# A change to a kernel

A Trainium2 kernel in Tile. Each change is traced through the code before it is run; then its result is given, and at the end why.

## The inputs

From the reference program:

~~~python
D_MODEL = 1024
BATCH = 1
SEQ = 512
DEPTH = 2
BLOCK = 128
EPS = 1e-6
HEAD_DIM = 64
SB_HEADS = 8
SW_HEADS = 8
SW_KV_HEADS = 2
SW_GROUP = SW_HEADS // SW_KV_HEADS
WINDOW = 128
SB_WIDTH = SB_HEADS * HEAD_DIM
SW_Q_WIDTH = SW_HEADS * HEAD_DIM
SW_KV_WIDTH = SW_KV_HEADS * HEAD_DIM
EVEN_SPLITS = [SB_WIDTH, SB_WIDTH, SB_WIDTH, SW_Q_WIDTH, SW_KV_WIDTH, SW_KV_WIDTH]
EVEN_IN_WIDTH = sum(EVEN_SPLITS)
EVEN_OUT_WIDTH = SB_WIDTH + SW_Q_WIDTH
REL_BUCKETS = 32
REL_MAX_DIST = 128
MLA_HEADS = 16
MLA_NOPE_DIM = 64
MLA_ROPE_DIM = 32
MLA_V_DIM = 64
MLA_Q_RANK = 384
MLA_KV_RANK = 256
MLA_DOWN_WIDTH = MLA_Q_RANK + MLA_KV_RANK + MLA_ROPE_DIM
ROPE_THETA = 10000.0
FFN_HIDDEN = -(-8 * D_MODEL // (3 * 256)) * 256
N_EVEN = (DEPTH + 1) // 2
N_ODD = DEPTH // 2
F32 = jnp.float32
DEPTH_2 = 1
MIX_DIM = D_MODEL
RWKV_HEADS = 8
RWKV_HEAD_DIM = 64
RWKV_DIM = RWKV_HEADS * RWKV_HEAD_DIM
LORA_W = 64
LORA_A = 64
LORA_G = 128
DIFF_HEADS = 4
DIFF_HEAD_DIM = 64
Q_BLOCK = 128
def setup_inputs(seed=0):
    out = dict(first_inputs(seed))
    for name, value in second_inputs(seed + 1).items():
        if name != "x":
            out[name + "_2"] = value
    return out
def setup_inputs(seed=0):
    import zlib
    import numpy as np
    out = dict(_drawn_inputs(seed))
    spreads = {}
    factors = {'even_sinks': 2.958,
     'mla_q_norm': 8.0,
     'mla_kv_norm': 7.014,
     'k_k_2': 8.0,
     'ln_x_b_2': 5.959,
     'lambda_q1_2': 4.301,
     'lambda_k1_2': 4.157,
     'lambda_q2_2': 5.789,
     'conv_b_2': 3.486}
    for name, (base, spread) in spreads.items():
        noise = np.random.default_rng([zlib.crc32(name.encode()), seed]).standard_normal(out[name].shape)
        drawn = base * np.exp(spread * noise) if base else spread * noise
        out[name] = __import__('jax').numpy.asarray(drawn.astype(out[name].dtype))
    for name, factor in factors.items():
        out[name] = (out[name] * factor).astype(out[name].dtype)
    return out
~~~

## The kernel

This version passes the check below. Parts that the changes do not touch are left out, as marked.

~~~python
import math
from contextlib import ExitStack
import numpy as np
import concourse.bass as bass
import concourse.tile as tile
from concourse import mybir
F32 = mybir.dt.float32
F32R = mybir.dt.float32r
I32 = mybir.dt.int32
AF = mybir.ActivationFunctionType
ALU = mybir.AluOpType
AX = mybir.AxisListType
# ... lines 13 to 15 left out
D = 1024
NT = 8
FF = 2816
NF = 22
# ... lines 20 to 30 left out
class Edge:
    def __init__(self, net):
        self.net, self.qs = net, [[], []]
        self.sums = net.pb[3].tile([128, S], F32, tag="p", name="sums")
# ... lines 35 to 45 left out
    def norm(self, i):
        net, nc, tt = self.net, self.net.nc, slice(2 * i, 2 * i + 2)
        n = len(self.qs[i])
        for j, q in enumerate(self.qs[i]):
            for t in (2 * i, 2 * i + 1):
                nc.tensor.matmul(self.sums[:, t:t + 1], q[:, t * 128:t * 128 + 128], net.ones[:, 0:1],
                                 start=j == 0 and t == 2 * i, stop=j == n - 1, skip_group_check=True)
        v = net.sm.tile([128, 2], F32, tag="v4", name="v4", bufs=4)
        nc.vector.tensor_scalar(out=v, in0=self.sums[:, tt], scalar1=1.0 / D, scalar2=1e-6, op0=ALU.mult, op1=ALU.add)
        col = net.rsqrt(v, [128, 2], "r4", EDGE)
        nc.vector.tensor_tensor(out=self.dg[:, tt, :], in0=net.ident.unsqueeze(1).to_broadcast([128, 2, 128]),
                                in1=col.unsqueeze(2).to_broadcast([128, 2, 128]), op=ALU.mult)
    def spread(self, i):
        nc = self.net.nc
        ps = self.sums[:, 256:512]
        nc.tensor.matmul(ps, self.net.ones, self.dg[:, 2 * i:2 * i + 2, :].rearrange("p a b -> p (a b)"), start=True, stop=True)
        nc.scalar.copy(out=self.r[:, HALVES[i]], in_=ps)
class Net:
    def __init__(self, tc, A, stack, dbg=None):
# ... lines 65 to 69 left out
        self.xp = stack.enter_context(tc.tile_pool(name="xp", bufs=1))
        self.sm = stack.enter_context(tc.tile_pool(name="sm", bufs=2))
        self.wk = stack.enter_context(tc.tile_pool(name="wk", bufs=2))
# ... lines 73 to 82 left out
    def gap(self, stack, name, at, to, side="left"):
        n = (to - at) % 128 // 4
        if n:
            p_ = stack.enter_context(self.tc.tile_pool(name=name, bufs=1, side=side))
# ... lines 87 to 98 left out
    def trig(self):
        nc = self.nc
        pos = self.xp.tile([128, S], I32, tag="xh0", name="posi")
# ... lines 102 to 108 left out
        v.tensor_scalar(out=a, in0=a, scalar1=self.col("freq"), scalar2=None, op0=ALU.mult)
# ... lines 110 to 120 left out
        v.tensor_scalar(out=n, in0=n, scalar1=self.col("rot_b"), scalar2=self.col("rot_c"), op0=ALU.mult, op1=ALU.add)
        yield
        v.scalar_tensor_tensor(out=a, in0=a, scalar=self.col("rot_a"), in1=n, op0=ALU.mult, op1=ALU.add)
# ... lines 124 to 127 left out
    def col(self, name, k=0, n=1):
        o = CV[name] + k
        return self.cv[:, o:o + n]
# ... lines 131 to 133 left out
    def pool(self, stack, name, bufs=1, space=None):
        kw = {"reuse_waits": "tile"} if space is None else {"space": space}
        return stack.enter_context(self.tc.tile_pool(name=name, bufs=bufs, **kw))
    def chunk(self, ap, eng=None, raw=None, parts=None):
# ... lines 138 to 141 left out
        hi, lo = parts or [self.wp.tile([128, 1024], F32R, tag=n_, name=n_, bufs=2) for n_ in ("whi", "wlo")]
# ... lines 143 to 202 left out
    def bcast(self, psp, col, name, tag="r"):
        nc = self.nc
        dg = self.sm.tile([128, 4, 128], F32, tag="dg", name="dg", bufs=1)
        nc.vector.tensor_tensor(out=dg, in0=self.ident.unsqueeze(1).to_broadcast([128, 4, 128]),
                                in1=col.unsqueeze(2).to_broadcast([128, 4, 128]), op=ALU.mult)
# ... lines 208 to 215 left out
    def rms(self, psp, dim, eps, name, tag="r"):
# ... lines 217 to 222 left out
        col = self.rsqrt(v, [128, 4], "r4", FAST[0])
        return col, self.bcast(psp, col, name, tag)
    def xsplit(self, gname, tag="x"):
        xh = [self.xp.tile([128, S], F32R, tag=f"{tag}h{k}", name=f"xh{k}") for k in range(NT)]
        xl = [self.xp.tile([128, S], F32R, tag=f"{tag}l{k}", name=f"xl{k}") for k in range(NT)]
        for k in range(NT):
            self.prep(k, self.x[k], self.col(gname, k), xh[k], xl[k])
        return xh, xl
    def even_attn(self):
        nc, A = self.nc, self.A
        with ExitStack() as st:
# ... lines 234 to 246 left out
            col, rbc = self.rms(pa, D, 1e-6, "rbc", "a")
            va = pp.tile([128, 4, 512], F32, name="va")
            vb = pp.tile([128, 4, 128], F32, name="vb")
            pss = [p_.tile([128, S], F32, tag=n_, name="psv") for p_, n_ in ((pz, "s"), (pz, "s"), (pz, "s"), (pg, "g"))]
            self.dense_tok(pss, [A["w_va"][c] for c in range(4)], 512, xh, xl, self.early)
            for t in range(4):
                nc.scalar.activation(out=va[:, t, :], in_=pss[t], func=AF.Copy, scale=col[:, t:t + 1])
# ... lines 254 to 266 left out
            def keys(wap, pool, tag):
# ... lines 268 to 276 left out
            def qk(p):
                q = queries(A["w_qka"][2 * p], 0.125, "a")
                return list(zip(q, keys(A["w_qka"][2 * p + 1], w2, "a")))
# ... lines 280 to 297 left out
            nc.vector.tensor_scalar(out=self.nsink, in0=self.col("sink", 0, 8), scalar1=-1.0, scalar2=None, op0=ALU.mult)
            x = qk(0)
            sb_pair(0, x)
            kb = keys(A["w_kb"][0], pp, "b")
# ... lines 302 to 311 left out
            xs, ys, late = {}, {0: y}, [read]
            for o_ in ORD.split():
# ... lines 314 to 316 left out
                elif o_[0] == "q":
                    ys[p] = queries(A["w_qb"][p], -0.125, "b")
                elif o_[0] == "b":
                    sb_pair(p, xs[p], o_[2:])
                else:
                    if late:
                        late.pop()(self.mark)
# ... lines 324 to 329 left out
    def sb_head(self, qk, tri, v, po, pz, w2):
# ... lines 331 to 333 left out
        (qq, ql), (kk, kh) = qk
        later = []
        for kb in (3, 2, 1, 0):
# ... lines 337 to 340 left out
            mm(z, kh[:, c], ql[:, kb * 128:], start=False, stop=True, skip_group_check=True)
# ... lines 342 to 344 left out
            if kb == 2:
                self.mark = at.ins
# ... lines 347 to 362 left out
            for o, n2, parts2, ones2 in later:
                for part in parts2:
                    mm(z[:, n - n2:n], ones2, part, start=False, stop=True, skip_group_check=True)
            later.append((kb, n, parts, ws[1]))
# ... lines 367 to 372 left out
    def sw_bias(self, pp, w2, pa):
# ... lines 374 to 391 left out
        def read(mark):
            with self.tc.issue_after(mark):
                nc.scalar.dma_start(out=bias, in_=dv[:, :, 0:256])
        return bias, read
    def sw_head(self, h, q, k, vb, o, bias, pa, pb, w2):
# ... lines 397 to 413 left out
        nc.scalar.activation(out=st[:, 8:12], in_=st[:, 0:4], func=AF.Exp, bias=self.col("sink", h))
# ... lines 415 to 434 left out
    def project_out(self, banks, w, oh, ol, cut):
        v_, g_ = self.nc.vector, self.nc.gpsimd
# ... lines 437 to 443 left out
        with right, self.tc.tile_pool(name="po", bufs=1, side="right") as pw, self.tc.manual_schedule(engines={mybir.EngineType.PE}):
            n, ws, jobs = 1024 - 128 * cut, [], []
# ... lines 446 to 449 left out
            for i, c in enumerate(HALVES):
                for m in range(8):
                    p_, n_ = banks[(8 * i + m) % len(banks)]
                    ps = p_.tile([128, S], F32, tag=n_, name="pso")[:, 0:256]
                    if not i:
                        ws.append([pw.tile([128, n], F32R, name=f"w{j}{m}") for j in "hl"])
                        self.chunk(self.A[w][m][:, cut * 128:], g_ if m in PJL else None, None, ws[m])
                    jobs.append((m, ps))
# ... lines 458 to 460 left out
                    for m_, ps in jobs:
# ... lines 462 to 464 left out
                    jobs = []
# ... lines 466 to 470 left out
    def mla_attn(self):
        nc, A = self.nc, self.A
        with ExitStack() as st:
# ... lines 474 to 478 left out
            col, rbc = self.rms(pr, D, 1e-6, "rbc")
# ... lines 480 to 487 left out
            kh, kl = [[[pp.tile([128, S], F32R, name=f"k{n}{e}{i}") for i in range(2)] for e in range(2)] for n in "hl"]
            tab = [pp.tile([128, S], F32, name=f"tab{e}") for e in range(2)]
            def down(m):
                p_, n_ = next(places)
                ps = p_.tile([128, S], F32, tag=n_, name="psd")
# ... lines 493 to 495 left out
            def latent(ms, base, gname, dim, name):
                for i, m in enumerate(ms):
# ... lines 498 to 500 left out
                    self.prep(i, c, self.col(gname, i), ch[base + i], cl[base + i])
# ... lines 502 to 526 left out
            for i in range(2):
                nc.scalar.copy(out=ke[0][i][64:128], in_=psr[64:128])
                nc.scalar.copy(out=ke[1][i][0:64], in_=psr[0:64])
                for e in range(2):
                    r = slice(64 - 64 * e, 128 - 64 * e)
                    self.split(kh[e][i][r], kl[e][i][r], ke[e][i][r], nc.gpsimd)
            oh, ol = [[self.xp.tile([128, S], F32R, tag=f"x{n}{k}", name=f"o{n}{k}") for k in range(8)] for n in "hl"]
            kw = None
            for p in range(8):
# ... lines 536 to 541 left out
                kt = [(ke[e][p % 2], kh[e][p % 2], kl[e][p % 2]) for e in range(2)]
# ... lines 543 to 628 left out
    def ffn(self, i, edge):
        nc, A = self.nc, self.A
        v_, s_ = nc.vector, nc.scalar
        wg, wd = A[f"w_gu{i}"], A[f"w_dn{i}"]
        NP = NF // 2
        ET = mybir.EngineType
        with ExitStack() as st:
# ... lines 636 to 638 left out
            pw = st.enter_context(self.tc.tile_pool(name="ffr", bufs=1, side="right"))
            pg = self.banks(*FFB[i])
            place = lambda n: pp.tile([128, 4, 256], F32R if n != "y" else F32, tag="a", name=n, bufs=8)
            own = [(pp, f"t{j}") for j in range(12)] + [(self.xp, f"x{n}{k}") for k in range(8) for n in "hl"]
            own = iter(own + own[8:12])
            two = lambda t: t.rearrange("p (a b) -> p a b", a=2)
            def piece():
                p_, tag = next(own)
# ... lines 647 to 649 left out
            def scaled(q):
                c = HALVES[q // 2]
                for k in range(4):
                    kk = k + 4 * (q % 2)
                    v_.scalar_tensor_tensor(out=y[q][:, k, :], in0=self.x[kk][:, c], scalar=self.col(f"ffn_norm{i}", kk),
# ... lines 655 to 659 left out
            def term(n, x, z):
                t[n] = place("y")
                v_.tensor_sub(out=t[n], in0=x(), in1=z())
                T[n] = self.parts4(t[n], piece)
# ... lines 664 to 666 left out
            def load(b, p, tag=None):
                if p < NP:
# ... lines 669 to 683 left out
            def later(n, fn):
                due.setdefault(now[0] + n, []).append(fn)
            def bank(name):
                return pg.tile([128, S], F32, name=name)
            def pre_c(p):
                sm[p] = pw.tile([128, 1024], F32, tag="s", name="s", bufs=1)
                v_.tensor_add(out=sm[p], in0=raw[2, p], in1=raw[3, p])
# ... lines 691 to 716 left out
            def gated(out, gate, up):
                s_.activation(out=out, in_=gate, func=AF.Silu)
                later(1, lambda: v_.tensor_tensor(out=out, in0=out, in1=up, op=ALU.mult))
            def hidden(p):
                if p < NP - 1:
                    done[p] = place("ah"), place("al")
                else:
                    done[p] = [pw.tile([128, 4, 256], F32R, tag=f"r{b}", name="a", bufs=2) for b in (2, 3)]
                h, l = done[p]
                s_.copy(out=h[:, 0, :], in_=hq[p])
                s_.copy(out=h[:, 1:4, :], in_=hr[p])
                v_.tensor_sub(out=l[:, 0, :], in0=hq[p], in1=f(h[:, 0, :]))
                v_.tensor_sub(out=l[:, 1:4, :], in0=hr[p], in1=f(h[:, 1:4, :]))
            def first(p):
                hq[p] = w2.tile([128, 256], F32, tag="hq", name="hq", bufs=3)
                gated(hq[p], p1[p][:, 0:256], p1[p][:, 256:512])
            def others(p):
                hr[p] = w2.tile([128, 3, 256], F32, tag="hr", name="hr", bufs=1)
                gated(hr[p], cs[p][:, :, 0, :], cs[p][:, :, 1, :])
            def each(n):
                if n == 0:
                    hq[0] = w2.tile([128, 256], F32, tag="hq", name="hq", bufs=3)
                elif 0 not in hr:
                    hr[0] = w2.tile([128, 3, 256], F32, tag="hr", name="hr", bufs=1)
                gated(hr[0][:, n - 1, :] if n else hq[0], quads[n][:, 0:256], quads[n][:, 256:512])
            def run(job, p):
                if job == "q":
                    _, n, q, start = p
                    if start:
                        quads[n] = bank("c")
                    mm(quads[n], (job, p), q, start)
# ... lines 748 to 754 stand in the diff
                    s1[p] = w2.tile([128, S], F32, tag="s1", name="s1", bufs=3)
                    s_.copy(out=s1[p], in_=p1[p])
                elif job == "b":
                    mm(p1[p], (job, p), "B21", False)
                    later(1, lambda: first(p))
                elif job == "c":
                    pb[p] = bank("pb")
                    mm(pb[p], (job, p), "T1", True)
                    m5[p] = self.sm.tile([128, S], F32, tag="rq", name="m5", bufs=1)
                    s_.copy(out=m5[p], in_=pb[p])
                    later(1, lambda: v_.tensor_tensor(out=m5[p], in0=m5[p], in1=s1[p], op=ALU.add))
                elif job == "d":
                    pa[p] = bank("pa")
                    mm(pa[p], (job, p), "T2", True)
                    u[p] = w2.tile([128, S], F32, tag="u", name="u", bufs=1)
                    v_.tensor_tensor(out=u[p], in0=s1[p], in1=pa[p], op=ALU.add)
                elif job == "e":
                    mm(pb[p], (job, p), "B22", False)
                    cs[p] = w2.tile([128, 3, 2, 256], F32, tag="c", name="c", bufs=1)
                    v_.tensor_tensor(out=cs[p][:, 0], in0=two(u[p]), in1=two(pb[p]), op=ALU.add)
                elif job == "f":
                    mm(pa[p], (job, p), "T3", False)
                    v_.tensor_tensor(out=cs[p][:, 2], in0=two(m5[p]), in1=two(pa[p]), op=ALU.add)
# ... lines 778 to 784 stand in the diff
                        others(p)
                        later(2, lambda: hidden(p))
                else:
                    r, m, x0, x1 = p
                    ps = bank("pd")
                    wh, wl = ws.pop((job, p))
                    flat = lambda t, e: t[:, 2 * e:2 * e + 2, :].rearrange("p a b -> p (a b)")
                    for x in range(x0, x1):
                        for e in range(2):
                            c = slice(256 * (x - x0) + 128 * e, 256 * (x - x0) + 128 * e + 128)
                            self.mm3(ps, wh[:, c], wl[:, c], flat(done[x][0], e), flat(done[x][1], e),
                                     x == x0 and e == 0, x == x1 - 1 and e == 1)
                    v_.tensor_tensor(out=self.x[m], in0=self.x[m], in1=ps, op=ALU.add)
            q = lambda b, n, t, start: ("q", (b, n, t, start))
            jobs = [q("A11", 0, "B11", True), q("A21", 2, "B11", True), ("a", 1), ("a", 2),
                    q("A12", 0, "B21", False), q("A22", 2, "B21", False), ("b", 1), ("b", 2),
                    q("A11", 1, "B12", True), q("A21", 3, "B12", True), q("A12", 1, "B22", False), q("A22", 3, "B22", False)]
            rounds = [(r, min(r + ROUND, NP)) for r in range(0, NP, ROUND)]
# ... lines 803 to 809 stand in the diff
                    if j == "D":
                        jobs.append(next(D))
                    elif j != "G":
                        jobs.append((j, p))
                    elif p > 1:
                        jobs.append(("g", p - 1))
            jobs.append(("g", NP - 1))
            jobs += list(D)
            down, dq, nd = {}, [(n, j) for n, j in enumerate(jobs) if j[0] == "D"], [0]
            split_at = {}
            def loads(n):
                while nd[0] < len(dq) and dq[nd[0]][0] <= n + 7 and (nd[0] < 3 or dq[nd[0] - 3][1] in split_at):
                    r, m, x0, x1 = dq[nd[0]][1][1]
# ... lines 823 to 833 stand in the diff
                    if j == "e":
# ... lines 835 to 842 stand in the diff
                raw[key or (b, p)] = r
                nc.sync.dma_start(out=r, in_=wg[p, b])
            fetch = {0: [lambda: block(1, 2, None, 3)], 1: [lambda: block(0, 0, None, 3, "A11")],
                     2: [lambda: load(0, 1), lambda: block(2, 0, None, 3, "A21"), lambda: load(2, 1), lambda: load(3, 1)],
                     5: [lambda: load(3, 2)], 9: [lambda: load(1, 1)], 10: [lambda: load(2, 2)]}
            with self.tc.manual_schedule(engines={ET.PE, ET.DVE, ET.Activation, ET.SP}):
                with self.tc.high_priority(HP):
                    block(0, 0, None, 3, "A11")
                    block(2, 0, None, 3, "A21")
                    block(0, 1, None, 3)
                    block(0, 2, 0, 1)
                    block(1, 0, 1, 1, "A12")
                    block(3, 0, 2, 2, "A22")
                    block(1, 1, 3, 2)
                    for n in range(2):
                        ahead(n)
                    quadrant("B11", 0)
                    quadrant("B21", 1)
                for n, (j, p) in enumerate(jobs):
                    now[0] = n
                    for fn in due.pop(n, []):
# ... lines 864 to 875 stand in the diff
                        for _ in range(2):
                            next(trig, None)
                        if p[1] == 6 and (not i or FAST[1]):
                            for _ in trig:
                                pass
                            self.tables()
                for n in sorted(due):
                    for fn in due[n]:
                        fn()
    def squares(self, k, src, c=slice(0, S), tag="acc"):
        nc = self.nc
        if k == 0:
            if c.start == 0:
                self.acc = self.sm.tile([128, S], F32, tag=tag, name="acc", bufs=1)
            nc.scalar.activation(out=self.acc[:, c], in_=src[:, c], func=AF.Square)
        else:
            t = self.wk.tile([128, S], F32, tag="sqt", name="sqt")[:, c]
            nc.scalar.activation(out=t, in_=src[:, c], func=AF.Square)
            return nc.gpsimd.tensor_add(out=self.acc[:, c], in0=self.acc[:, c], in1=t)
    def bridge(self, psp):
        nc = self.nc
        gg = self.sm.tile([128, 8], F32, name="gg", bufs=1)
        nc.vector.tensor_tensor(out=gg, in0=self.col("final_norm", 0, 8), in1=self.col("ln_pre", 0, 8), op=ALU.mult)
        xh = [self.xp.tile([128, S], F32R, tag=f"xh{k}", name=f"xh{k}") for k in range(NT)]
        xl = [self.xp.tile([128, S], F32R, tag=f"xl{k}", name=f"xl{k}") for k in range(NT)]
        acc2 = self.sm.tile([128, S], F32, tag="rq", name="acc2", bufs=1)
        for k in range(NT):
            self.prep(k, self.x[k], gg[:, k:k + 1], xh[k], xl[k])
            gf = self.col("final_norm", k)
# ... lines 905 to 923 left out
        def keep(ks):
            pin = self.tc.keep_in_program_order
            if ks[0] == 0:
                got["b"] = self.bcast(psp, got["rf"], "rkv")
                self.hsp = self.A["scratch"].tile([NT, 128, S], F32, tag="hsp", name="hsp", bufs=1)
            for k in ks:
                pin(nc.vector.scalar_tensor_tensor(out=self.x[k], in0=self.x[k], scalar=self.col("final_norm", k), in1=got["b"], op0=ALU.mult, op1=ALU.mult))
                if k:
                    pin(nc.scalar.dma_start(out=self.hsp[k - 1], in_=self.x[k - 1]))
            if k == 7:
                pin(nc.scalar.dma_start(out=self.hsp[7], in_=self.x[7]))
        return xh, xl, norms, keep
# ... lines 936 to 951 left out
    def block2_attn(self):
        nc, A = self.nc, self.A
        v_, g_, s_, t_ = nc.vector, nc.gpsimd, nc.scalar, nc.tensor
        with ExitStack() as st:
# ... lines 956 to 961 left out
            xh, xl, norms, keep = self.bridge(pr)
            c8 = pp.tile([128, 64], F32, name="c8")
            omm, oka, hw0, ha0 = c8[:, 0:14], c8[:, 14:18], c8[:, 18:22], c8[:, 22:26]
            v_.tensor_scalar(out=omm, in0=self.col("mu", 0, 14), scalar1=-1.0, scalar2=1.0, op0=ALU.mult, op1=ALU.add)
            v_.tensor_scalar(out=oka, in0=self.col("k_a", 0, 4), scalar1=-1.0, scalar2=1.0, op0=ALU.mult, op1=ALU.add)
            v_.tensor_scalar(out=hw0, in0=self.col("w_decay0", 0, 4), scalar1=0.5, scalar2=None, op0=ALU.mult)
            v_.tensor_scalar(out=ha0, in0=self.col("w_iclr0", 0, 4), scalar1=0.5, scalar2=None, op0=ALU.mult)
            sel2 = self.col("headsel", 0, 2)
            rks = c8[:, 32:40]
            for t in range(4):
                v_.tensor_scalar(out=rks[:, 2 * t:2 * t + 2], in0=sel2, scalar1=self.col("r_k", t), scalar2=None, op0=ALU.mult)
# ... lines 973 to 981 left out
            for i in range(2):
                g_.memset(pb[i][:, 0:1], 0.0)
                g_.memset(e2[i][:, :, 0:1], 1.0)
# ... lines 985 to 992 left out
            def bank(name="psr"):
                p_, n_ = banks[npb[0] % 4]
                npb[0] += 1
                return p_.tile([128, S], F32, tag=n_, name=name)
# ... lines 997 to 1000 left out
            def shift(m, out, ps):
# ... lines 1002 to 1004 left out
                v_.scalar_tensor_tensor(out=out, in0=b[:, 0:S], scalar=self.col("mu", m), in1=out, op0=ALU.mult, op1=ALU.add)
# ... lines 1006 to 1008 left out
            def decays(t):
                d = T[t]
                sw = d["sw"] = w2.tile([128, S], F32, tag="sw", name="sw")
                aa = d["aa"] = w2.tile([128, S], F32, tag="aa", name="aa")
                tc_ = slice(t * 128, t * 128 + 128)
                ps = pc.tile([128, S], F32, tag="c", name="psw")
                t_.matmul(ps, lora[0:64, tc_], wa[0:64], start=True, stop=True)
                self.sigmoid(sw, ps, hw0[:, t:t + 1])
                ps = pc.tile([128, S], F32, tag="c", name="psa")
                t_.matmul(ps, lora[64:128, tc_], wa[64:128], start=True, stop=True)
                self.sigmoid(aa, ps, ha0[:, t:t + 1])
                v_.tensor_tensor_scan(out=sw, data0=smask, data1=sw, initial=0.0, op0=ALU.mult, op1=ALU.add)
                E2 = d["E2"] = e2[t % 2]
                s_.activation(out=E2[:, :, 1:65], in_=sw.rearrange("p (c t) -> p c t", t=64), func=AF.Exp, scale=-DECAY)
                s_.activation(out=sw, in_=sw, func=AF.Exp, scale=DECAY)
                v_.tensor_copy(out=dcs[:, t, :], in_=E2[:, :, 64])
            def project(t, name, m, mid=None, bufs=2):
                T[t][name] = w2.tile([128, S], F32, tag=name, name=name, bufs=bufs)
                shifted(m + t, T[t][name], g_ if name in WP else None, mid)
            def norm1(t):
                d = T[t]
                kk = d["kk"] = w2.tile([128, S], F32, tag="kk", name="kk")
                s_.activation(out=kk, in_=d["k"], func=AF.Square, scale=self.col("k_k", t))
                pn = py.tile([128, S], F32, tag="y", name="pn")
                for b in range(4):
                    t_.matmul(pn[:, 2 * b:2 * b + 2], kk[:, b * 128:b * 128 + 128], sel2, start=True, stop=True)
                n2 = self.sm.tile([128, 8], F32, tag="n2", name="n2")
                v_.tensor_scalar(out=n2, in0=pn[:, 0:8], scalar1=1e-24, scalar2=None, op0=ALU.max)
                rn = self.rsqrt(n2, [128, 8], "rn")
                rnb = d["rnb"] = self.wk.tile([128, 4, 2, 64], F32, tag="sqt", name="rnb")
                s_.copy(out=rnb, in_=rn.rearrange("p (b e) -> p b e", e=2).unsqueeze(3).to_broadcast([128, 4, 2, 64]))
            def norm2(t):
                d = T[t]
                k, kk, aa, sw, r, E2 = (d[n_] for n_ in ("k", "kk", "aa", "sw", "r", "E2"))
                pn = py.tile([128, S], F32, tag="y", name="pnb")
                for b in range(4):
                    t_.matmul(pn[:, b * 128:b * 128 + 128], d["rnb"][:, b].rearrange("p e f -> p (e f)"), self.ident, start=True, stop=True)
                v_.scalar_tensor_tensor(out=kk, in0=k, scalar=self.col("k_k", t), in1=pn, op0=ALU.mult, op1=ALU.mult)
                art = ar[t].rearrange("p (c x) k -> p c (x k)", x=2)
# ... lines 1048 to 1060 stand in the diff
                bh = d["bh"] = w2.tile([128, 4, 2, 64], F32, tag="aa", name="bh")
                kh = d["kh"] = w2.tile([128, 4, 2, 64], F32, tag="kk", name="kh")
                dc = dcs[:, t, :].rearrange("p (c x) -> p c x", x=2).unsqueeze(3).to_broadcast([128, 4, 2, 64])
                B4 = B.rearrange("p c (x y) -> p c x y", y=64)
                for x in range(2):
                    g_.tensor_tensor(out=bh[:, :, 1 - x, :], in0=B4[:, :, x, :], in1=dc[:, :, x, :], op=ALU.mult)
                g_.tensor_tensor(out=kh, in0=K, in1=dc, op=ALU.mult)
                if t == 0:
                    self.dump("ar0", ar[0].rearrange("p c t -> p (c t)"))
                    self.dump("bk0", bk[0].rearrange("p c t -> p (c t)"))
            def turn(t, name):
                d, c = T[t], slice(t * 128, t * 128 + 128)
                src = d[name]
                if name != "v":
                    src = src.rearrange("p b x y -> p (b x y)")
                pt = pr.tile([128, 4, 128], F32, tag="r", name="pt")
                for b in range(4):
                    t_.transpose(pt[:, b, :], src[:, b * 128:b * 128 + 128], self.ident)
                if name == "v":
                    s_.copy(out=vt[:, :, c], in_=pt)
                    return
                for x in range(2):
                    h0 = slice(64 * (x ^ (name == "bh")), 64 * (x ^ (name == "bh")) + 64)
                    s_.copy(out=bkt[h0, x::2, c], in_=pt[h0])
            def bonus(t):
                pbon = pc.tile([128, 4, 2], F32, tag="c", name="pbon")
# ... lines 1087 to 1091 left out
            places = [[(self.xp, f"x{i}") for i in range(4)], [(self.xp, f"x{i}") for i in range(4, 8)],
                      [(w2, "k"), (w2, "r"), (w2, "sw"), (pp, "wa")], [(pp, "lora"), (w2, "k"), (w2, "r"), (w2, "sw")]]
            G = pp.tile([128, 64, 32], F32, tag="dv", name="G")[:, 0:32, :]
            def within(t, ii):
                for i in ii:
                    par, e = i // 2, i % 2
                    p_, n_ = ((pc, "c"), (pc, "c"), (py, "y"), (pc, "c"))[i]
                    ps = p_.tile([128, 4, 128], F32, tag=n_, name="pslm")
# ... lines 1100 to 1102 left out
                    p_, n_ = places[t][i]
                    l_ = lms[par, e, t] = p_.tile([128, 4, 128], F32, tag=n_, name="lms")
                    v_.tensor_tensor(out=l_, in0=ps, in1=lmask[:, par, :].unsqueeze(1).to_broadcast([128, 4, 128]), op=ALU.mult)
                    for b in range(2):
                        u = slice(64 - 64 * par + 32 * b, 96 - 64 * par + 32 * b)
                        src = l_[u, :, 64 - 64 * par + 32 * b:96 - 64 * par + 32 * b]
                        if b:
                            g_.tensor_scalar(out=G[u, 2 * t + e::8, :], in0=src, scalar1=1.0, scalar2=None, op0=ALU.mult)
                        else:
                            s_.copy(out=G[u, 2 * t + e::8, :], in_=src)
            dp = [(pp, f"d{i}") for i in range(4)] + [(w2, "aa"), (w2, "aa"), (w2, "kk"), (w2, "kk")]
            dq, dk = [None] * 4, [None] * 4
            def diff_qk(i, eng, mid=None):
                h, w = i // 2, (dq, dk)[i % 2]
                if i % 2 == 0:
                    for j, w_ in ((1, dk), (0, dq)):
                        p_, n_ = dp[i + j]
                        w_[h] = p_.tile([128, S], F32, tag=n_, name=f"dqk{i + j}")
                ps = bank("psd")
                self.dense(ps, [A["w_in2"][14 + i]], xh, xl, eng, mid)
                v_.scalar_tensor_tensor(out=w[h], in0=ps, scalar=1.0 if i % 2 else -0.125, in1=rbc, op0=ALU.mult, op1=ALU.mult)
            def diff_v(half):
                pss = [p_.tile([128, 2, 256], F32, tag=n_, name="psdv") for p_, n_ in ((pz, "s"), (ptp, "t"))]
                for c in range(2):
                    hi, lo = self.chunk(A["w_dv"][2 * half + c], g_)
                    for j in range(4):
                        k, cc = 4 * c + j, slice(j * 256, j * 256 + 256)
                        for t in range(4):
                            o, tb = pss[t // 2][:, t % 2, :], slice(t * 128, t * 128 + 128)
                            for i, (a, b) in enumerate(((xh, hi), (xh, lo), (xl, hi))):
                                t_.matmul(o, a[k][:, tb], b[:, cc], start=k == 0 and i == 0 and t % 2 == 0,
                                          stop=k == 7 and i == 2, skip_group_check=True)
                        if k < 7:
                            yield
                for t in range(4):
                    s_.activation(out=dv[:, t, half * 256:half * 256 + 256], in_=pss[t // 2][:, t % 2, :], func=AF.Copy, scale=rc[:, t:t + 1])
            def slot(t, i):
                for n_ in SLOTS[0 if t == 0 else 2 if t == 4 else 1][i].split():
                    n_, x = (n_ + ":").split(":")[:2]
                    if n_ in ("turn", "bonus", "within", "late"):
# ... lines 1143 to 1150 stand in the diff
                    else:
                        {"norm1": norm1, "norm2": norm2, "decays": decays}[n_](t)
            with self.tc.manual_schedule(engines={mybir.EngineType.PE}):
                first = [bank(), bank()]
                ws = [self.chunk(A["w_in2"][m]) for m in range(2)]
                for ks in (range(7), (7,)):
                    for ps, (hi, lo) in zip(first, ws):
                        for k in ks:
                            c = slice(k * 128, k * 128 + 128)
                            self.mm3(ps, hi[:, c], lo[:, c], xh[k], xl[k], k == 0, k == 7)
                rc = norms()
                kr = [bank(), bank()]
                self.dense(kr[0], [A["w_in2"][6]], xh, xl)
                rbc = self.bcast(pr, rc, "rbc")
                shift(0, wa, first[0])
                s_.activation(out=wa[0:64], in_=wa[0:64], func=AF.Tanh)
                shift(1, gl, first[1])
                self.sigmoid(gl, gl, 0.0)
                for t in range(5):
                    for i, (name, m) in enumerate((("k", 6), ("r", 2), ("v", 10))):
                        steps = (lambda: slot(t, 2 * i)), (lambda: slot(t, 2 * i + 1))
                        if t == 0 and i < 2:
                            T[t][name] = w2.tile([128, S], F32, tag=name, name=name)
                            if i:
                                self.dense(kr[i], [A["w_in2"][m]], xh, xl, None, steps[0])
                            shift(m, T[t][name], kr[i])
                        elif t < 4:
# ... lines 1178 to 1186 left out
                for i in range(4, 8):
                    diff_qk(i, g_)
# ... lines 1189 to 1192 left out
            xs2, uv2, bv2, y2 = [pp.tile([128, 1056], F32, tag=f"bk{i}", name=n_)[:, 0:1024].rearrange("p (a b) -> p a b", a=2) for i, n_ in enumerate(("xs", "uv", "bv", "yy"))]
            yv = lambda t, c: t[:, c % 2, :].rearrange("p (h v) -> p h v", v=64)
            zero = pp.tile([128, S], F32R, tag="zq", name="zero")
            g_.tensor_scalar(out=zero.rearrange("p (a b) -> p a b", a=4), in0=self.ident.unsqueeze(1).to_broadcast([128, 4, 128]),
# ... lines 1197 to 1200 left out
            def rest():
# ... lines 1202 to 1205 left out
                for i in range(2):
                    S2.append(self.xp.tile([128, 4, 2, 64], F32, tag=f"xh{i}", name=f"S{i}"))
                    g_.memset(S2[i], 0.0)
# ... lines 1209 to 1211 left out
            def head_done(h):
                p_, n_ = dp[2 * h + 1]
                mh[4 + h] = p_.tile([128, S], F32R, tag=n_, name=f"mh{4 + h}")
                p_, n_ = dp[2 * h - 2] if h else (w2, "v")
                ml[4 + h] = p_.tile([128, S], F32R, tag=n_, name=f"ml{4 + h}", bufs=None if h else 1)
                self.split(mh[4 + h], ml[4 + h], dq[h])
            work = self.diff_heads(dq, dk, dv, dist2, lam, take, ptp, head_done)
            fill = lambda n, of=work: [next(of, None) for _ in range(n)]
            banks = {}
            def chunk_in(c):
                cp, par = c // 2, c % 2
                U, V = E[1 - par], E[par]
                p_, n_ = ((pr, "r"), (py, "y"))[c % 2]
                b = banks[c] = p_.tile([128, 512], F32, tag=n_, name="pxy")
# ... lines 1226 to 1229 left out
            def chunk_out(c):
# ... lines 1231 to 1235 left out
                if par:
                    bv, y = yv(bv2, cp), yv(y2, cp)
                    g_.tensor_tensor(out=bv, in0=vt[:, cp, :].rearrange("p (h v) -> p h v", v=64),
                                     in1=bon[:, cp, :].unsqueeze(2).to_broadcast([128, 8, 64]), op=ALU.mult)
                    g_.tensor_tensor(out=y, in0=y, in1=bv, op=ALU.add)
                    self.group_norm(y)
            def norm_out(cp):
# ... lines 1243 to 1245 left out
                for t in range(4):
                    s_.activation(out=yr[t][:, cp * 128:cp * 128 + 128], in_=pt[:, t, :], func=AF.Identity,
                                  scale=self.col("ln_x_w", t), bias=self.col("ln_x_b", t))
# ... lines 1249 to 1255 left out
            with self.tc.manual_schedule(engines={mybir.EngineType.PE}):
                TT = [pp.tile([128, 4, 2, 64], F32, tag=n_, name="TT") for n_ in ("pb0", "pb1", "e20", "e21")]
                pm = pp.tile([128, 4, 8, 32], F32, tag="bk2", name="pm")
                half = [(64 - 64 * par, slice(64 - 64 * par, 96 - 64 * par), slice(96 - 64 * par, 128 - 64 * par)) for par in range(2)]
                for t in range(4):
                    for _, lo, hi in half:
                        g_.memset(TT[t][hi, :, :, 0:32], 0.0)
# ... lines 1263 to 1284 left out
                for c in range(8):
# ... lines 1286 to 1307 left out
                    if c < 7:
# ... lines 1309 to 1311 left out
                        for e in range(2):
# ... lines 1313 to 1315 left out
                            else:
                                old = S2[c % 2][E[e], :, e, :]
                                g_.tensor_tensor(out=new, in0=old, in1=dcs[E[e], :, c:c + 1].to_broadcast([64, 4, 64]), op=ALU.mult)
# ... lines 1319 to 1333 left out
            for t in range(4):
# ... lines 1335 to 1337 left out
                self.split(mh[t], ml[t], yr[t], g_ if t in SPL else v_)
# ... lines 1339 to 1346 left out
            def weights(m):
# ... lines 1348 to 1350 left out
                elif m in (3, 7):
# ... lines 1352 to 1360 left out
            def early():
                dvt = pp.tile([128, 2, 1024], F32R, tag="dv", name="wk")
                own = [None, None, [pp.tile([128, 1056], F32R, tag=f"bk{i}", name="wk")[:, 0:1024] for i in (2, 3)], (dvt[:, 0, :], dvt[:, 1, :])]
                ws.extend(self.chunk(A["w_gu2"][m], None, None, own[m]) for m in range(NFIRST))
# ... lines 1365 to 1374 left out
            self.post(self.take, product, mh, ml, "ln_post", lambda m: mo[m // 2][:, m % 2, :], 2, weights,
                      lambda k, c: self.prep(k, self.x[k], self.col("ln_ffn_pre", k), xh[k], xl[k], c, "rkv"), early, after)
        return xh, xl, first
    def post(self, take, product, yh, yl, gname, spare, nh, kept, then, early=lambda: None, after=lambda i, mid: mid()):
# ... lines 1379 to 1381 left out
        for m in range(8 - nh):
# ... lines 1383 to 1386 left out
            nc.scalar.activation(out=mo[m], in_=ps, func=AF.Copy, scale=self.col(gname, m))
# ... lines 1388 to 1393 left out
        sums = take("n")
# ... lines 1395 to 1401 left out
        def half(i, at={}):
            c, qs, n = halves[i], [sq], 0
            for m, w in zip(range(8 - nh, 8), ws):
# ... lines 1405 to 1412 left out
                nc.scalar.activation(out=mo[m][:, c], in_=ps, func=AF.Copy, scale=self.col(gname, m))
                qs.append(q)
            return qs
        def norm(i, qs):
            tt = slice(2 * i, 2 * i + 2)
            for j, q in enumerate(qs):
                for t in (2 * i, 2 * i + 1):
                    nc.tensor.matmul(sums[:, t:t + 1], q[:, t * 128:t * 128 + 128], self.ones[:, 0:1],
                                     start=j == 0 and t == 2 * i, stop=j == nh, skip_group_check=True)
            v = self.sm.tile([128, 2], F32, tag="v4", name="v4", bufs=4)
            nc.vector.tensor_scalar(out=v, in0=sums[:, tt], scalar1=1.0 / D, scalar2=1e-6, op0=ALU.mult, op1=ALU.add)
            col = self.rsqrt(v, [128, 2], "r4", FAST[3])
            nc.vector.tensor_tensor(out=dg[:, tt, :], in0=self.ident.unsqueeze(1).to_broadcast([128, 2, 128]),
                                    in1=col.unsqueeze(2).to_broadcast([128, 2, 128]), op=ALU.mult)
# ... lines 1427 to 1453 left out
        v_ = self.nc.vector
# ... lines 1455 to 1496 left out
    def diff_heads(self, dq, dk, dv, dist2, lam, take, pt, done):
        nc = self.nc
        n4 = [(h, b) for h in range(4) for b in BORD[h]]
        sc, ws, po, sums, late = {}, {}, {}, {}, []
# ... lines 1501 to 1503 left out
        def squares(h):
            e = self.sm.tile([128, 4], F32, tag="deps", name="deps")
            nc.vector.scalar_tensor_tensor(out=e, in0=sums[h], scalar=1e-5 / (1.0 - LAM_INIT) ** 2, in1=sums[h], op0=ALU.mult, op1=ALU.mult)
            v4, _ = self.meansq(pt, 128 * (1.0 - LAM_INIT) ** 2, e, "t")
            r = self.rsqrt(v4, [128, 4], "r4", FAST[2])
            late.append((2, lambda: norm(h, r)))
        def norm(h, r):
            rb = self.bcast(pt, r, "rq", "t")
            nc.vector.scalar_tensor_tensor(out=dq[h], in0=dq[h], scalar=self.col("subln"), in1=rb, op0=ALU.mult, op1=ALU.mult)
            done(h)
        for i in range(16 + LAG[1]):
            if i < 16:
                h, b = n4[i]
                n = 128 * b + 128
                if i % 4 == 0:
                    sums[h] = self.sm.tile([128, 4], F32, tag="dsum", name="dsum")
                sb = sums[h][:, b:b + 1]
# ... lines 1521 to 1532 left out
            if j >= 0:
# ... lines 1534 to 1537 left out
                if j % 4 == 3:
# ... lines 1539 to 1541 left out
                    late.append((1, lambda h=h: squares(h)))
                yield
            due, late[:] = [g for n, g in late if n == 0], [(n - 1, g) for n, g in late if n]
            for g in due:
                g()
        while late:
            late.pop(0)[1]()
            yield
    def conv_ffn(self, xh, xl, first, out):
        nc, A = self.nc, self.A
        with ExitStack() as st:
            pp = self.pool(st, "cf", 1)
            w2 = self.pool(st, "cfw", 2)
            col, rbc = self.rms(self.last, D, 1e-6, "rq", "t")
# ... lines 1556 to 1622 left out
def tiles(w, cols=None):
    K, M = w.shape
    return np.ascontiguousarray(w.reshape(K // 128, 128, M // 128, 128).transpose(2, 1, 0, 3).reshape(M // 128, 128, K))
def ktiles(w, n):
    K, M = w.shape
    return np.ascontiguousarray(w.reshape(K // (128 * n), n, 128, M).transpose(0, 2, 1, 3).reshape(K // (128 * n), 128, n * M))
# ... lines 1629 to 1632 left out
def layout(I):
    I = {k: np.asarray(v) for k, v in I.items()}
# ... lines 1635 to 1675 left out
    sw = (r32 + 16) % 32
    o["w_mdn"] = tiles(wd[:, np.concatenate([384 + np.arange(256), 640 + np.concatenate([r32, sw, r32, sw]), np.arange(384)])])
    uq = I["mla_w_uq"][0]
    n64 = np.arange(64)
    rot = np.concatenate([64 + r32, 64 + sw])
# ... lines 1681 to 1708 left out
    vec("k_a", I["k_a_2"][0])
# ... lines 1710 to 1746 left out
    r0 = np.maximum(rel, 1).astype(np.float32)
# ... lines 1748 to 1758 left out
EDGE = 1
TPL = (4,)
AHEAD = 3
PJL = ()
PJN = (1, 3)
ATN = (0, 1)
ROUND = 3
EB = (2, 2, 1, 1, 7)
VF = (3, 2, 2, 2)
WARM = (13,)[0]
MG = (1, 0, 2, 3, 3)
PLACES = (0, 0, 1, 1, 0, 0)
FFB = ((0, 0, 1, 1, 1, 2, 2), (0, 0, 1, 1, 1, 2, 2))
NAT = (3, 9, 2)
NFIRST = (4,)[0]
OORD = (0, 1, 5, 6, 2, 3, 4)
KORD = (4, 5, 6, 0, 1, 2, 3, 7)
TAIL = (1,)
U = (0, 1, 2, 3)
V = (3, 2, 1, 0)
BORD = (U, U, U, U)
MKL = (1, 1)
MQL = (1, 1)
ORD = 'k1 b1 s0 k2 q1 k3 s1 q2 b2 b3 q3 s2 s3'
DONE = [4, 0, 1, 5, 2, 3, 6, 7]
ON_DVE = (11, 15)
SPL = (2, 3)
# ... lines 1786 to 1793 stand in the diff
FAST = (0, 0, 0, 1)
POOL = (1, 3, 5, 7)
def build(tc, A, out):
    with ExitStack() as st:
        A["scratch"] = st.enter_context(tc.tile_pool(name="scratch", bufs=2, space=DRAM))
        net = Net(tc, A, st)
        net.ffn(0, net.even_attn())
        net.ffn(1, net.mla_attn())
        net.conv_ffn(*net.block2_attn(), out)
def kernel(**inputs):
    import concourse.bacc as bacc
    from concourse.bass_utils import run_bass_kernel_spmd
    nc = bacc.Bacc("TRN2", target_bir_lowering=False, num_devices=1)
    arrays = layout(inputs)
    A = {n: nc.dram_tensor(n, a.shape, mybir.dt.from_np(a.dtype), kind="ExternalInput").ap() for n, a in arrays.items()}
    out = nc.dram_tensor("outT", (NT, 128, S), F32, kind="ExternalOutput").ap()
    with tile.TileContext(nc, schedule_with_timeline_sim=True) as tc:
        build(tc, A, out)
    r = run_bass_kernel_spmd(nc, [arrays], core_ids=[0])
    return np.ascontiguousarray(r.results[0]["outT"].reshape(D, S).T).reshape(1, S, D)
~~~

## The check

Each version is built for the chip and then run in the instruction-level simulator with its race detector on. The run must end, and the outputs must be finite and agree with the reference within bounds. A version can fail by a data race, a semaphore race, a deadlock, NaN or inf, wrong values, a read of memory that it has not written, or a refusal by the build. The simulator fills memory that was never written with NaN and refuses most reads of bytes that still belong to an earlier tile. Tile gives a tile its slot at its first write; tiles of one tag take their slots in the order in which the code first writes them, while other ready work may be reordered; a deadlock over slots is found when the kernel is built.

## Change 1, to the kernel above

~~~diff
--- before.py
+++ after.py
@@ -748,7 +748,7 @@
                     if not start:
                         later(1, lambda: each(n))
                         if n == 3:
-                            later(3, lambda: hidden(0))
+                            later(6, lambda: hidden(0))
                 elif job == "a":
                     p1[p] = bank("p1")
                     mm(p1[p], (job, p), "B11", True)
@@ -778,7 +778,10 @@
                 elif job == "g":
                     mm(pa[p], (job, p), "T4", False)
                     v_.tensor_tensor(out=cs[p][:, 1], in0=two(s1[p]), in1=two(pa[p]), op=ALU.add)
-                    if p < NP - 1:
+                    if p == 1:
+                        others(p)
+                        later(3, lambda: hidden(p))
+                    elif p < NP - 1:
                         later(1, lambda: others(p))
                         later(3, lambda: hidden(p))
                     else:
@@ -803,7 +806,7 @@
             D = iter([("D", (r, m, *r_)) for r, r_ in enumerate(rounds) for m in range(8)])
             for p in range(1, NP):
                 if p < 3:
-                    order = "cGdef"
+                    order = "cdGef"
                 else:
                     order = ("acGdbefDD", "aDcGDdDbeDf", "aDcDGdbef")[p % ROUND]
                 for j in order:
@@ -823,11 +826,11 @@
                     t = down[r, m, x0, x1] = early()
                     nc.sync.dma_start(out=t[:, :256 * (x1 - x0)], in_=wd[m][:, 256 * x0:256 * x1])
                     nd[0] += 1
-            def ahead(n):
+            def ahead(n, sums=True):
                 if n < len(jobs):
                     split(*jobs[n])
                     split_at[jobs[n]] = n
-                if n + 1 < len(jobs):
+                if n + 1 < len(jobs) and sums:
                     j, p = jobs[n + 1]
                     if j == "c":
                         pre_c(p)
@@ -835,8 +838,8 @@
                         pre_e(p)
             also = {0: [lambda: edge.norm(1)], 1: [lambda: edge.spread(1)]}
             turn = {2: lambda: quadrant("B12", 2), 3: lambda: quadrant("B22", 3),
-                    4: lambda: term("T1", lambda: y[2], lambda: y[0]), 6: lambda: term("T2", lambda: y[3], lambda: t["T1"]),
-                    8: lambda: term("T3", lambda: y[3], lambda: y[2]), 13: lambda: term("T4", lambda: y[1], lambda: t["T2"])}
+                    5: lambda: term("T1", lambda: y[2], lambda: y[0]), 7: lambda: term("T2", lambda: y[3], lambda: t["T1"]),
+                    9: lambda: term("T3", lambda: y[3], lambda: y[2]), 16: lambda: term("T4", lambda: y[1], lambda: t["T2"])}
             trig = self.trig() if i == 0 else iter(())
             def block(b, p, tag, n, key=None):
                 r = early() if tag is None else pw.tile([128, 1024], F32, tag=f"r{tag}", name="r", bufs=n)
@@ -864,12 +867,14 @@
                         fn()
                     for fn in fetch.get(n, []):
                         fn()
-                    ahead(n + 2)
+                    ahead(n + 2, n != 13)
                     if n > 4:
                         loads(n)
                     if n in turn:
                         turn[n]()
                     run(j, p)
+                    if n == 13:
+                        pre_c(2)
                     for fn in also.get(n, []):
                         fn()
                     if j == "D" and p[0] == len(rounds) - 1:
@@ -1048,13 +1053,13 @@
                 v_.scalar_tensor_tensor(out=art[:, :, 64:192].rearrange("p c (x k) -> p c x k", x=2), in0=kk.rearrange("p (c x t) -> p c x t", x=2, t=64),
                                         scalar=-1.0, in1=E2[:, :, 0:64].rearrange("p (c x) t -> p c x t", x=2), op0=ALU.mult, op1=ALU.mult)
                 v_.tensor_tensor(out=kk, in0=kk, in1=aa, op=ALU.mult)
-                g_.tensor_scalar(out=aa, in0=aa, scalar1=self.col("k_a", t), scalar2=oka[:, t:t + 1], op0=ALU.mult, op1=ALU.add)
+                v_.tensor_scalar(out=aa, in0=aa, scalar1=self.col("k_a", t), scalar2=oka[:, t:t + 1], op0=ALU.mult, op1=ALU.add)
                 v_.tensor_tensor(out=k, in0=k, in1=aa, op=ALU.mult)
                 bkv = bk[t]
                 B = bkv[:, :, 64:192]
                 K = bkv.rearrange("p c (x y) -> p c x y", y=64)[:, :, 0::3, :]
                 v_.tensor_tensor(out=B, in0=kk.rearrange("p (c t) -> p c t", t=128), in1=sw.rearrange("p (c t) -> p c t", t=128), op=ALU.mult)
-                v_.tensor_tensor(out=K, in0=k.rearrange("p (c x t) -> p c x t", x=2, t=64), in1=sw.rearrange("p (c x t) -> p c x t", x=2, t=64), op=ALU.mult)
+                self.keys = v_.tensor_tensor(out=K, in0=k.rearrange("p (c x t) -> p c x t", x=2, t=64), in1=sw.rearrange("p (c x t) -> p c x t", x=2, t=64), op=ALU.mult).ins
                 v_.tensor_tensor(out=art.rearrange("p c (x k) -> p c x k", k=64)[:, :, 0::3, :], in0=r.rearrange("p (c x t) -> p c x t", x=2, t=64),
                                  in1=E2[:, :, 1:65].rearrange("p (c x) t -> p c x t", x=2), op=ALU.mult)
                 g_.tensor_tensor(out=r, in0=r, in1=k, op=ALU.mult)
@@ -1143,8 +1148,14 @@
                         {"turn": lambda: turn(t - 1, x), "bonus": lambda: bonus(t - 1), "late": lambda: norm2(t - 1),
                          "within": lambda: within(t - 1, [int(x)])}[n_]()
                     elif n_ == "keep":
-                        if t < 2:
+                        if t == 0:
                             keep([int(c) for c in x])
+                        elif t == 1:
+                            with self.tc.issue_after(self.keys):
+                                keep([int(c) for c in x])
+                    elif n_ == "own":
+                        if t == 1:
+                            decays(t)
                     elif n_ == "next":
                         if t < 3:
                             decays(t + 1)
@@ -1786,8 +1797,8 @@
 FILLS = (2, 2, 1, 6, 6, 0, 0)
 LAG = (2, 3)
 WP = ()
-SLOTS = [["", "", "", "", "norm1 decays", "next keep:01"],
-         ["late keep:2", "turn:v keep:3", "keep:4", "within:0 within:1 norm1 keep:5", "turn:bh bonus keep:6", "next turn:kh within:2 within:3 keep:7"],
+SLOTS = [["", "", "", "", "norm1 decays", "keep:01"],
+         ["late keep:2", "turn:v own keep:3", "keep:4", "within:0 within:1 norm1 keep:5", "turn:bh bonus keep:6", "next turn:kh within:2 within:3 keep:7"],
          ["late", "turn:v", "", "within:0 within:1", "within:2 within:3 bonus", "turn:bh turn:kh"]]
 CUT = (5, 5)
 NEWT = 1
~~~

### Trace

1. The diff, hunk by hunk.
 - `hidden(0)` moves from `later(3)` to `later(6)`: tiles `ah`/`al` of tag `a`, reads of `hq[0]`, `hr[0]`.
 - Job g with p == 1 calls `others(1)` at once: tag `hr` (bufs=1), reads `cs[1]`.
 - For p < 3 the order becomes `cdGef`: PE order, `pa` banks, splits.
 - `ahead` gains `sums`; at n == 13 `pre_c(2)` moves behind `run`: tag `s` (bufs=1).
 - T1 to T4 move to turns 5, 7, 9, 16: tag `a` (bufs=8) and `piece()` tags.
 - `norm2`: the rescale of `aa` goes from GpSimd to Vector; `self.keys` is stored.
 - `slot`: `keep` at t == 1 is under `issue_after(self.keys)`; `own` is new.
 - `SLOTS`: `decays(1)` leaves t=0 slot 5 for t=1 slot 1: tags `sw`, `aa`, `c`, and `e2[1]`.

2. Job numbers. The first list gives 0 to 11: 0 q0, 1 q2, 2 a1, 3 a2, 4 q0, 5 q2, 6 b1, 7 b2, 8 q1, 9 q3, 10 q1, 11 q3. Previously: 12 c1, 13 d1, 14 e1, 15 f1, 16 c2, 17 g1, 18 d2, 19 e2, 20 f2. Now 17 is d2 and 18 is g1, the rest unchanged. Then 21 a3, 22 c3, 23 g2, 24 d3, 25 b3, 26 e3, 27 f3, 28 and 29 D. D positions do not move, so `loads` sees the same indices.

3. PSUM: is d2's `pa[2] = bank("pa")` a wait on `pa[1]`, which g1 at 18 still accumulates into? With a single `pa` bank and PE in manual order this would be a deadlock. `self.banks` is left out. The printed code limits it: `bank` passes neither tag nor bufs. Jobs 0 and 1 hold two `c` banks at once, and a1 and a2 hold two `p1` banks. A uniform bufs=1 per name would already hang at job 1; bufs=2 over c, p1, pb, pa, pd would need 10 banks of 8. `FFB` has seven entries, and `Edge.sums` lies in `pb[3]`, which makes eight.

4. If the seven entries serve as a rotation, the allocations are q0, q2, p1[1], p1[2], q1, q3, pb1, pa1, pb2, pa2, p1[3], pb3. Job g allocates nothing, so this sequence is unchanged. `pa2` is tenth and follows the third, `p1[1]`, whose reads are `s1` at job 2 and `first(1)` at 7 and 8. At 17, `pa1` is in the place of q0, `pb2` in that of q2, `pa2` in that of `p1[1]`: distinct. The exact mapping is in unseen lines; what is printed fits a shared set.

5. `cs` with bufs=1: `cs[2]` is first written in e2 at 19. `cs[1]` is read by Silu at 18 inside `others(1)`, and its multiply is due at 19. Due functions run before `run(19)`, so it precedes the write of `cs[2]`. With the old `later(1)` the multiply would be at 20, behind e2; the immediate call removes that cycle. For p=2: g2 23, others 24, multiply 25, e3 26, in order.

6. `hr` with bufs=1: `hr[1]` is first written at 18. `hidden(0)`, due at 11+6=17, reads `hr[0]` earlier. `each(3)` is at 12 and its multiply at 13. `hq` has three slots; `hq[3]` comes at 26, after `hidden(0)`. `hidden(1)` is due at 21, after the multiply of 19. `hidden(2)` is at 26 and the first D at 28, so `done[0..2]` exist.

7. Other single buffers. `u[2]` at 17: `u[1]` was read at 14. `m5[2]` at 16: `m5[1]` was read by f1 at 15; its own add is due at 17, before f2. `s1[1]` is read at 18 and the three slots of `s1` next turn at 21.

8. Terms: T1 at 5 before c1 at 12; T2 at 7 before 13; T3 at 9 before 15; T4 at 16 before g1 at 18. Tag `a`: four `y` and four T make eight, and `hidden(0)` takes the ninth and tenth at 17, after T4's read of `y[1]`. Their order is kept. `own` has 12+16+4 = 32 pieces, four per quadrant or term if consumed evenly, so T4 would reuse `t8`..`t11`, those of B12, used last by jobs 8 and 9. T4 at 16 is past that.

9. `pre_c(2)`: previously in `ahead(15)` at n=13. Now it follows `run(13)`. `split(c2)` is in `ahead(16)` at n=14, after it. `sm[1]` serves up to `pre_e(1)` at n=11. `raw[2,2]` is fetched at 10 and `raw[3,2]` at 5. `split(d2)` moves to n=15 and `pre_e(2)` stays at n=16, still after it. `split(g1)` moves to n=16, ahead of its job. Any refill triggered inside `split` is in left-out lines, but splits and PE jobs swap together.

10. `norm2`: the `aa` rescale on Vector takes SBUF fp32 and two [P,1] fp32 scalars, which the Trainium skill's VectorE page allows. Tile orders it by dependency with the multiplies around it.

11. `self.keys` before use: t=0 has only `keep:01`, without the mark. At t=1 slot 0 `late` runs `norm2(0)` and sets it, then `keep:2` uses it. `norm2(1)` is at t=2. The added edges go from later Vector instructions to an earlier one, and pins also follow trace order, so no cycle. Does `within(0)` in tags `x0`..`x3` outrun the spills? The DMAs of x0 to x3 are traced by `keep:4`, before `within` in slot 3.

12. Tag `aa`, two slots. New order: aa0, bh0, aa1, aa2, bh1, aa3, bh2, bh3. aa1 takes aa0's slot, read last in `norm2(0)`. aa2 at t=1 slot 5 needs bh0, whose `turn:bh` is slot 4, earlier on PE. bh1 takes aa1's slot after its last read. aa3 at t=2 slot 5 follows bh1's turn in slot 4. bh2 and bh3 follow aa2's and aa3's last reads. Slots come from a free pool, since the earlier order also had out-of-turn lifetimes.

13. `sw1` is written after `norm2(0)`; `sw2` finds sw0's slot free. `decays(1)` at t=1 supplies `aa`, `sw`, `E2` and `dcs` for `norm2(1)` at t=2; `norm1(1)` needs none of them. `turn`, `bonus` and `within` for t-1=0 do not use T[1]. The two `pc` tiles are freed by sigmoids that wait on nothing later.

14. Weighing. The riskiest new access is `pa[2]` opened before g1 closes `pa[1]`; the printed pool arguments and seven `FFB` entries point to separate banks. Next is `cs[2]`, closed by the immediate `others(p)`. No certain fault was found; the forecast is a pass, with remaining doubt in the unseen `banks` and `split`.

Verdict before the run: it passes the check (chance of passing: 82 in 100).

### Result

The version passed the check. It also gave the right result on a Trainium2 chip.

## Why change 1 passed

A near version deadlocked:

~~~text
DeadlockException: Deadlock detected!
Tile posi_5863 (needed by I-5864, InstDMACopy from kernel.py::102) is waiting for a slot of tag 'xh0' of pool 'xp' (bufs=1); all of that tag's slots are held by t_2666.
Tile r_3274 (needed by I-3275, InstDMACopy from kernel.py::675) is waiting for a slot of tag 'r0' of pool 'ffr' (bufs=1); all of that tag's slots are held by r_3061.
Tile c_3265 (needed by I-3266, InstTensorTensor from kernel.py::774) is waiting for a slot of tag 'c' (without tag= or offset=, a tile's tag is its name) of pool 'ffw' (bufs=1); all of that tag's slots are held by c_3087.
[cut]
~~~

From that version to this one:

~~~diff
--- before.py
+++ after.py
@@ -779,5 +779,8 @@
                     mm(pa[p], (job, p), "T4", False)
                     v_.tensor_tensor(out=cs[p][:, 1], in0=two(s1[p]), in1=two(pa[p]), op=ALU.add)
-                    if p < NP - 1:
+                    if p == 1:
+                        others(p)
+                        later(3, lambda: hidden(p))
+                    elif p < NP - 1:
                         later(1, lambda: others(p))
                         later(3, lambda: hidden(p))
~~~

The easiest place to break is the single slot of tag `c`: `cs[p] = w2.tile([128, 3, 2, 256], F32, tag="c", name="c", bufs=1)`, first written by a Vector add in job e. The last reader of `cs[1]` is the multiply that `gated` queues with `later(1, ...)`. Order `"cdGef"` puts g1 at 18 and e2 directly behind it at 19. The new `if p == 1: others(p)` issues the Silu at 18, so the multiply is due at 19, and the loop runs due functions before `run(j, p)`. The Vector queue thus reads `cs[1]` before e2 writes `cs[2]`.

The near version lacks that branch. There `later(1, lambda: others(p))` puts the Silu at 19 and the multiply at 20, behind e2's add. Vector is in `manual_schedule`, so that order is fixed: the add waits for a slot that only a later Vector instruction frees. The message agrees: `c_3265`, an InstTensorTensor, waits on tag `c`, held by `c_3087`; likely `cs[2]` and `cs[1]`. The waits on `xh0` and `r0` are likely followers. In the earlier kernel g1 stood at 17, one job before d2, so the multiply fell at 19 ahead of e2. The rule comes from the code, and the message confirms it.

The trace in hindsight. The forecast was right. Step 5 decided it: it counted Silu 18, multiply 19, e2 19, and named the multiply at 20 as the cycle without the immediate call. The near run confirms that. Step 7 is false in "the three slots of `s1` next turn at 21": a3 at 21 takes the third slot for the first time, and the first reuse is a4 at job 30. Steps 3 and 4 rested on left-out `banks` and an assumed rotation, step 8 on evenly consumed pieces, step 9 on the unseen `split`. The pass settles that those places do not fail in this version, though not the mapping assumed. Step 14 ranked `pa[2]` above `cs[2]`; the near run shows a real fault only at the latter.

To carry over. When a job order changes under a manual schedule, recount each delayed call, including a delay nested inside another, and check that the last reader of a `bufs=1` tile is still issued before the next tile's first write on the same engine.
